# A change to a kernel

A Trainium2 kernel in raw Bass. Each change is traced through the code before it is run; then its result is given, and at the end why.

## The inputs

From the reference program:

~~~python
D_MODEL = 1024
BATCH = 1
SEQ = 512
DEPTH = 1
D_MIX = D_MODEL
ATT_HEADS = 8
ATT_HEAD_DIM = 64
ATT_WIDTH = ATT_HEADS * ATT_HEAD_DIM
DILATED_PATTERNS = ((128, 1), (512, 4), (2048, 16))
Q_BLOCK = 128
ROPE_THETA = 10000.0
GLA_HEADS = 4
GLA_KEY_DIM = 64
GLA_VAL_DIM = 128
GLA_KEY_WIDTH = GLA_HEADS * GLA_KEY_DIM
GLA_VAL_WIDTH = GLA_HEADS * GLA_VAL_DIM
GLA_GATE_RANK = 16
GLA_GATE_NORMALIZER = 16.0
GLA_CHUNK = 64
IN_SPLITS = (ATT_WIDTH, ATT_WIDTH, ATT_WIDTH, GLA_KEY_WIDTH, GLA_KEY_WIDTH,
             GLA_VAL_WIDTH, GLA_VAL_WIDTH, GLA_GATE_RANK)
D_IN = sum(IN_SPLITS)
N_EXPERTS = 32
TOP_K = 4
D_FF = D_MODEL
SWIGLU_LIMIT = 7.0
SWIGLU_ALPHA = 1.702
MOE_BLOCK = 128
NORM_EPS = 1e-6
N_MOD = 6
CHUNK = 64
D_MIX_2 = D_MODEL
D_POOL = D_MIX_2 // 2
POOL_WINDOWS = (2, 4, 8, 16)
N_POOL_GROUPS = len(POOL_WINDOWS)
POOL_GROUP = D_POOL // N_POOL_GROUPS
D_RWKV = D_MIX_2 - D_POOL
RWKV_HEAD = 64
N_RWKV_HEADS = D_RWKV // RWKV_HEAD
DECAY_LORA = 64
def setup_inputs(seed=0):
    out = dict(first_inputs(seed))
    for name, value in second_inputs(seed + 1).items():
        if name != "x":
            out[name + "_2"] = value
    return out
def setup_inputs(seed=0):
    import zlib
    import numpy as np
    out = dict(_drawn_inputs(seed))
    spreads = {}
    factors = {'b_gate_up': 6.79,
     'b_down': 8.0,
     'g_post_ffn': 3.218,
     'pool_scale_2': 3.828,
     'a0_2': 3.377,
     'k_k_2': 7.205,
     'k_a_2': 2.739,
     'gn_gain_2': 3.206,
     'gn_bias_2': 7.855}
    for name, (base, spread) in spreads.items():
        noise = np.random.default_rng([zlib.crc32(name.encode()), seed]).standard_normal(out[name].shape)
        drawn = base * np.exp(spread * noise) if base else spread * noise
        out[name] = __import__('jax').numpy.asarray(drawn.astype(out[name].dtype))
    for name, factor in factors.items():
        out[name] = (out[name] * factor).astype(out[name].dtype)
    return out
~~~

## The kernel

This version passes the check below. Parts that the changes do not touch are left out, as marked.

~~~python
from contextlib import ExitStack
import numpy as np
import concourse.bass as bass
from concourse import mybir
F32 = mybir.dt.float32
F32R = mybir.dt.float32r
I32 = mybir.dt.int32
U32 = mybir.dt.uint32
ALU = mybir.AluOpType
ACT = mybir.ActivationFunctionType
AX = mybir.AxisListType
P = 128
S = 512
NT = S // P
D = 1024
# ... lines 16 to 22 left out
NE, TOPK = 32, 4
SLOTS = 32
QUARTERS = 4
EXTRA = (S * TOPK) // (SLOTS + 1)
NBLK = NE + EXTRA
PLACES = -(-S // SLOTS)
CODES = NE * PLACES
LINE = 32
ENDS = 2 * P
TABLE = ENDS + NE + LINE
# ... lines 33 to 40 left out
PART = CHUNK // QUARTERS
# ... lines 42 to 45 left out
GLU_MAX = float(ALPHA * LIMIT / (1.0 + np.exp(-ALPHA * LIMIT)))
# ... lines 47 to 49 left out
LOG_DECAY = float(np.exp(-0.5))
# ... lines 51 to 100 left out
def count_constant():
    codes, inside = np.arange(CODES), np.arange(P) % SLOTS
# ... lines 103 to 105 left out
def token_constant():
    token = np.arange(S, dtype=np.float32).reshape(NT, P).T
    half = (np.arange(P) // SLOTS).astype(np.float32)
    return np.ascontiguousarray(np.concatenate([token, half[:, None]], 1))
# ... lines 110 to 118 left out
        self.sem, self.n = sem, 0
# ... lines 120 to 129 left out
        self.sb = lambda n, s, dt=F32, at=None: (at or ctx).enter_context(nc.sbuf_tensor(n, s, dt))
        self.sem = lambda n: ctx.enter_context(nc.semaphore(n))
# ... lines 132 to 140 left out
        def sem(name):
            own.append(self.nc.alloc_semaphore(name))
            return own[-1]
        ctx.callback(give_back)
        return sem
    def bank(self, n):
        return self.pp[n // 2][:, (n % 2) * 512:(n % 2) * 512 + 512]
def flat(ap):
    return ap.rearrange("p a b -> p (a b)")
def persistent(k):
    k.ident = k.sb("ident", [P, P])
    k.eps = k.sb("eps", [P, LINE])
    k.dest = k.sb("dest", [P, NT, TOPK], I32)
    k.gates = k.sb("gates", [P, NT, TOPK])
    k.gate_e = k.sb("gate_e", [P, NT, NE])
def routing(k, scope):
    k.top = k.sb("top", [P, NT, 8], at=scope)
    k.onehot = k.sb("onehot", [P, NT, TOPK, NE], at=scope)
    k.slots = k.sb("slots", [P, CODES], I32, at=scope)
    k.lane = k.sb("unit_lane", [P, P], at=scope)
    k.place = k.sb("place", [P, NT, TOPK], at=scope)
# ... lines 162 to 167 stand in the diff
    k.staging = k.nc.alloc_sbuf_tensor_at("staging", [P, STAGED * CHUNK], F32, offset=start)
    k.early = k.staging[:, 0:NT * D_IN + KT * D]
    k.under_w_out = start + 4 * NT * D_IN
    k.w_out = k.early[:, NT * D_IN:].rearrange("p (k n) -> p k n", k=KT)
    k.raw_in = [k.sem(f"raw_in{m}") for m in range(STAGED)]
    k.early_slab = lambda m: k.early[:, m * CHUNK:(m + 1) * CHUNK]
def stage_front(k, front):
    nc, d = k.nc, k.d
    k.sq = k.sb("sq", [P, NSQ - 1, P], at=front)
    k.x = k.sb("x", [P, NT, D], at=front)
    k.gate2 = k.sb("gate2", [P, D], at=front)
    k.mod = k.sb("mod", [P, 4, D], at=front)
    k.proj = k.early[:, 0:NT * D_IN].rearrange("p (t n) -> p t n", t=NT)
    k.log_count = k.sb("log_count", [P, NT, S], at=front)
    k.decay = k.sb("decay", [P, 2, NCH], at=front)
    KW = HG * DK
    scratch = flat(k.x[:])
    by_tile = lambda n: scratch[:, n * NT * KW:(n + 1) * NT * KW].rearrange("p (t n) -> p t n", t=NT)
    la, k.kl, tmp = by_tile(0), by_tile(1), scratch[:, 2 * NT * KW:3 * NT * KW]
# ... lines 187 to 196 left out
    with ExitStack() as ctx:
        sb = lambda n, s, dt=F32: k.sb(n, s, dt, at=ctx)
        sem = k.stage_semaphores(ctx)
# ... lines 200 to 210 left out
        b_row = (k.slots[0:1, :].bitcast(F32), k.onehot[0:1].rearrange("p t c e -> p (t c e)"))
# ... lines 212 to 309 left out
        with nc.Block() as block:
            @block.sync
            def _(sp):
                sp.dma_start(col[:], d["cols_1"]).then_inc(col_in, 16)
                sp.dma_start(k.x[:], d["x"].rearrange("(t p) n -> p t n", p=P)).then_inc(x_in, 16)
                for n, (kind, j, part) in enumerate(items):
                    if (kind, j) == ("in", 3):
                        sp.dma_start(table[:], d["rope"]).then_inc(rope_in, 16)
                        sp.wait_ge(lr_set, 1)
                        sp.dma_start(w_lr[0:RANK + 1, :], d["w_gate_lr"]).then_inc(w_lr_in, 16)
                    if (kind, j) == ("in", NIN - 2):
                        sp.dma_start(k.log_count[:], d["log_count"]).then_inc(rope_in, 16)
                    if n >= 6:
                        kind0, j0, part0 = items[n - 3 if n >= 9 else n - 6]
                        if kind0 == "in":
                            sp.wait_ge(w_ready, j0 + 1)
                        elif kind0 == "shift":
                            sp.wait_ge(shift_done, 2 * j0 + part0 + 1)
                        else:
                            sp.wait_ge(products_done, 2 * (j0 + (HEAD if kind0 == "row" else 0)) + part0 + 1)
                    if kind == "in":
                        w = w_in[:, :, first(j):first(j) + width(j)]
                    else:
                        b = block_of[kind](j)
                        w = w_mod[:, KT // 2 * part:KT // 2 * (part + 1), b * WB:(b + 1) * WB]
                    if n in (3, 4):
                        for t in range(2):
                            sp.dma_start(weights(n)[:, t], w[:, 2 * t:2 * t + 2, :]).then_inc(stage_in[place(n)], 16)
                        continue
                    sp.dma_start(weights(n), w).then_inc(stage_in[place(n)], 16)
            @block.scalar
            def _(act):
# ... lines 342 to 454 left out
            @block.gpsimd
            def _(pool):
                pool.memset(k.mod[:], 0.0).then_inc(mod_zero, 1)
                for n, name in enumerate(("g_post_mix", "g_pre_ffn", "g_post_ffn")):
                    if n:
                        pool.wait_ge(gain_used, n)
                    pool.dma_start(gain[:], row(d[name][0:1, :])).then_inc(gain_in, 16)
            @block.tensor
            def _(pe):
# ... lines 464 to 492 left out
                def project(j, qs=range(KT)):
# ... lines 494 to 496 left out
                    for t in range(NT):
                        if j:
                            pe.wait_ge(proj_done, (j - 1) * NT + t + 1)
                        tt = slice(t * P, (t + 1) * P)
# ... lines 501 to 616 left out
            @block.vector
            def _(dve):
# ... lines 619 to 627 left out
                def products(n, a, first):
                    kind, j, part = items[n]
                    arrived(dve, n)
                    for q in range(KT // 2):
                        w = rows_of(n, q)
                        c = silu_c[:, KT // 2 * part + q:KT // 2 * part + q + 1]
                        for side in range(2):
                            at = slice(side * WB // 2, (side + 1) * WB // 2)
# ... lines 636 to 643 left out
                    dve.sem_inc(products_done, 1)
                def scale_products(half):
                    for part in range(2):
                        products(items.index(("scale", half, part)), acc[:, half, :], None)
                    dve.sem_inc(scale_ready, 1)
                def row_products(b):
# ... lines 650 to 656 left out
                    dve.sem_inc(row_ready, 1)
# ... lines 658 to 662 left out
                def columns(half):
                    part = slice(4 * half, 4 * half + 4)
# ... lines 665 to 692 left out
                def rotate(t):
# ... lines 694 to 704 left out
                    dve.sem_inc(rope_done, 1)
# ... lines 706 to 748 left out
def mixers(k, front):
# ... lines 750 to 755 left out
    halves = [slice(0, DA), slice(DA, P)]
# ... lines 757 to 768 left out
    with ExitStack() as ctx:
        sb = lambda n, s, dt=F32: k.sb(n, s, dt, at=ctx)
        sem = k.stage_semaphores(ctx)
# ... lines 772 to 819 left out
        with nc.Block() as block:
            @block.sync
            def _(sp):
                sp.dma_start(g_gla[:], row(d["g_gla"][0:1, :])).then_inc(gain_in, 16)
                sp.dma_start(k.w_out, d["w_out"].rearrange("(k p) n -> p k n", p=P)).then_inc(k.w_out_in, 16)
                sp.wait_ge(zeros_set, 1)
                sp.dma_start(d["expert_rows"].rearrange("(b p) n -> p b n", p=SLOTS)[:, NE:, :],
                             zeros[0:SLOTS, :].unsqueeze(1).broadcast_to([SLOTS, EXTRA, D])).then_inc(zeros_out, 16)
                sp.wait_ge(zeros_out, 16)
            @block.tensor
            def _(pe):
# ... lines 831 to 874 left out
                def form(t):
                    tt = slice(t * P, (t + 1) * P)
# ... lines 877 to 919 left out
            @block.scalar
            def _(act):
                chain = k.act_chain.on(act)
                def exponent(u):
                    n = (pairs[u // 2][0] + 1) * P
                    act.wait_ge(scores_masked, u + 1)
                    if u >= 2:
                        act.wait_ge(probsT_ps, u - 1)
                    act.activation(probs[:, u % 2, 0:n], scores[:, u % 2, 0:n], ACT.Exp, scale=-1.0,
                                   bias=negmax[:, u:u + 1], accum_out=rowsum[:, u:u + 1]).then_inc(probs_ready, 1)
                def squares(t):
                    act.wait_ge(o_gated, t + 1)
                    if t >= 2:
                        act.wait_ge(o_summed, t - 1)
                    act.activation(square[:, t % 2].rearrange("p (b n) -> p b n", b=2),
                                   k.pp[3][:, :].rearrange("p (b n) -> p b n", b=2)[:, :, 0:2 * DV],
                                   ACT.Square).then_inc(o_squared, 1)
                def copy_inverse(g):
                    i = pairs[g * PER][0]
                    act.wait_ge(inv_ps, g + 1)
                    act.activation(k.catT[:, 0:PER, i * P:(i + 1) * P], by_pair(k.bank(6)), ACT.Copy
                                   ).then_inc(inv_copied, 1)
                for n in range(NP + 3):
                    if n % PER == 2 and n > PER:
                        copy_inverse(n // PER - 1)
                    if n < NP:
                        exponent(2 * n)
                        exponent(2 * n + 1)
                    if 1 <= n <= NP and not by_vector(n - 1):
                        copy_probs(act, n - 1)
                    if n - 1 in OUT_AT:
                        squares(OUT_AT.index(n - 1))
            @block.vector
            def _(dve):
# ... lines 954 to 964 left out
                def invert(g):
                    own = slice(g * HA, (g + 1) * HA)
# ... lines 967 to 1034 left out
def stage_router(k, front):
    nc, d = k.nc, k.d
    with ExitStack() as ctx:
        sb = lambda n, s, dt=F32: k.sb(n, s, dt, at=ctx)
        sem = k.stage_semaphores(ctx)
        turned = k.catT
        h2 = sb("h2", [P, NT, D])
# ... lines 1042 to 1047 left out
        count = sb("count_const", [P, CODES + P + PLACES])
        codes, insides, edges = (count[:, 0:CODES], count[:, CODES:CODES + P], count[:, CODES + P:])
        token = sb("token", [P, NT + 1])
# ... lines 1051 to 1056 left out
        code = sb("code", [P, NT, TOPK])
        at_slot = sb("at_slot", [P, 2, TOPK, P], F32R)
        at_code = sb("at_code", [P, 2, TOPK, CODES], F32R)
# ... lines 1060 to 1069 left out
        x_in = sem("x_back_in")
        o_root = sem("gla_root")
        cat_ready = sem("cat_ready")
        cat_ps = sem("cat_ps")
        catT_ready = sem("catT_ready")
        y_ps = sem("y_ps")
        y_sumsq = sem("y_sumsq")
        x_ready = sem("resid_ready")
        x_sumsq = sem("x_sumsq")
        y_read = sem("y_read")
        h2_ready = sem("h2_ready")
        h2_out = sem("h2_out")
        h2_ps = sem("h2_ps")
        h2T_ready = sem("h2T_ready")
        logits_ps = sem("logits_ps")
        chosen_ready = sem("chosen_ready")
        rank_ps = sem("rank_ps")
        total_ps = sem("total_ps")
        onehots_ready = sem("onehots_ready")
# ... lines 1089 to 1094 stand in the diff
            @block.sync
            def _(sp):
                sp.dma_start(k.x[:], d["x"].rearrange("(t p) n -> p t n", p=P)).then_inc(x_in, 16)
                sp.dma_start(w_router[:], d["router_w"].rearrange("(k p) n -> p k n", p=P)).then_inc(const_in, 16)
                sp.dma_start(b_router[:], row(d["router_b"][0:1, :])).then_inc(const_in, 16)
                sp.dma_start(count[:], d["count"]).then_inc(const_in, 16)
                sp.dma_start(token[:], d["token"]).then_inc(const_in, 16)
                sp.dma_start(d["gate2"], k.gate2[0:1, :]).then_inc(gate2_out, 16)
                def early_chunk(m):
                    chunk = (d["w_gate_up"][m * P:(m + 1) * P, :] if m < KT
                             else d["w_down"][(m - KT) * P:(m - KT + 1) * P, :])
                    sp.dma_start(k.early_slab(m), chunk).then_inc(k.raw_in[m], 16)
                for m in range(UNDER_PROJ):
                    early_chunk(m)
                for t in range(NT):
                    if t == NT - 1:
                        sp.wait_ge(y_ps, NT)
                        for m in range(UNDER_PROJ, EARLY):
                            early_chunk(m)
                    sp.wait_ge(x_ready, t + 1)
                    sp.dma_start(d["x_mixed"][t * P:(t + 1) * P, :], k.x[:, t, :]).then_inc(x_out, 16)
                    sp.wait_ge(h2_ready, t + 1)
                    sp.dma_start(d["h2"][t * P:(t + 1) * P, :], h2[:, t, :]).then_inc(h2_out, 16)
# ... lines 1118 to 1123 stand in the diff
                ones_sq = k.sq[:, ONES, :]
                def turn_cat(t):
                    pe.wait_ge(cat_ready, t + 1)
                    if t >= 2:
                        pe.wait_ge(catT_ready, t - 1)
                    for q in range(KT // 2):
                        mm = pe.transpose(k.bank(t % 2)[:, q * P:(q + 1) * P], k.cat[:, t, q * P:(q + 1) * P], ident)
                    mm.then_inc(cat_ps, 1)
                def project(t, half, parts=(0, 1)):
                    if t >= 2 and half == 0:
                        pe.wait_ge(y_read, t - 1)
                    if half:
                        pe.wait_ge(catT_ready, t + 1)
                    for n in parts:
                        for q in range(half * KT // 2, (half + 1) * KT // 2):
                            mm = pe.matmul(k.pp[1 + t % 2][:, n * 512:(n + 1) * 512],
                                           turned[:, q, t * P:(t + 1) * P],
                                           k.w_out[:, q, n * 512:(n + 1) * 512],
                                           start=(q == 0), stop=(q == KT - 1))
                    if half and parts[-1] == 1:
                        mm.then_inc(y_ps, 1)
                def turn_h2(t):
# ... lines 1146 to 1148 left out
                    for q in range(KT):
                        mm = pe.transpose(k.bank(6 + q // 4)[:, (q % 4) * P:(q % 4 + 1) * P],
                                          h2[:, t, q * P:(q + 1) * P], ident)
# ... lines 1152 to 1170 left out
                def list_slots(t):
                    pe.wait_ge(onehots_ready, t + 1)
                    for c in range(TOPK):
                        mm = pe.matmul(k.bank(2)[:, 0:CODES], at_slot[:, t % 2, c, :], at_code[:, t % 2, c, :],
# ... lines 1175 to 1219 left out
            @block.scalar
            def _(act):
# ... lines 1222 to 1230 left out
                def y_norm(t):
# ... lines 1232 to 1235 left out
                    act.sem_inc(y_sumsq, 1)
                def x_norm(t):
# ... lines 1238 to 1241 left out
                    act.sem_inc(x_sumsq, 1)
# ... lines 1243 to 1261 left out
            @block.vector
            def _(dve):
                chain = k.dve_chain.on(dve)
                over_c = lambda ap: ap.unsqueeze(1).broadcast_to([P, TOPK, NE])
                def residual(t):
# ... lines 1267 to 1270 left out
                    dve.sem_inc(y_read, 1)
                    dve.tensor_tensor(k.x[:, t, :], k.x[:, t, :], scaled[:], ALU.add).then_inc(x_ready, 1)
                def make_h2(t):
                    dve.wait_ge(x_sumsq, t + 1)
                    chain(dve.reciprocal(rstd[:, 1, t:t + 1], rstd[:, 1, t:t + 1]))
                    chain(dve.scalar_tensor_tensor(h2[:, t, :], k.x[:, t, :], rstd[:, 1, t:t + 1],
                                                   k.mod[:, 2, :], ALU.mult, ALU.mult))
                    dve.tensor_tensor(h2[:, t, :], h2[:, t, :], k.mod[:, 1, :], ALU.add).then_inc(h2_ready, 1)
# ... lines 1279 to 1290 left out
                def find_slots(t):
# ... lines 1292 to 1299 left out
                    dve.scalar_tensor_tensor(k.inside[:, t, :], k.place[:, t, :], -float(SLOTS), ranked[:, t, :],
                                             ALU.mult, ALU.add)
                    chain(dve.scalar_tensor_tensor(code[:, t, :], indexf[:, t, 0:TOPK], float(PLACES),
# ... lines 1303 to 1305 left out
                    for c in range(TOPK):
                        dve.tensor_scalar(at_slot[:, t % 2, c, :], insides, k.inside[:, t, c:c + 1], None,
                                          ALU.is_equal)
                        ins = dve.tensor_scalar(at_code[:, t % 2, c, :], codes, code[:, t, c:c + 1],
                                                token[:, t:t + 1], ALU.is_equal, ALU.mult)
# ... lines 1311 to 1337 left out
                total = total_bank[:, 0:NE]
                chain(dve.tensor_tensor(units[:], total.unsqueeze(2).broadcast_to([P, NE, PLACES]),
                                        edges.unsqueeze(1).broadcast_to([P, NE, PLACES]), ALU.is_gt))
                chain(dve.tensor_reduce(cnt[:, 0, :], units[:], AX.X, ALU.add))
                chain(dve.tensor_scalar(cnt[:, 0, :], cnt[:, 0, :], 1.0, None, ALU.max))
                chain(dve.tensor_tensor_scan(cnt[:, 1, :], ones[:], cnt[:, 0, :], 0.0, ALU.mult, ALU.add))
                dve.tensor_tensor(k.base[:], cnt[:, 1, :], cnt[:, 0, :], ALU.subtract)
                chain(dve.tensor_tensor(cmp[:, 0, :], cnt[:, 1, :], token[:, 0:1].broadcast_to([P, NE]),
                                        ALU.is_le))
                dve.tensor_reduce(col[:, 0:1], cmp[:, 0, :], AX.X, ALU.add)
                chain(dve.tensor_tensor(cmp[:, 1, :], cmp[:, 0, :], cnt[:, 0, :], ALU.mult))
                chain(dve.tensor_reduce(col[:, 2:3], cmp[:, 1, :], AX.X, ALU.add))
                dve.tensor_scalar(col[:, 0:1], col[:, 0:1], float(NE - 1), None, ALU.min)
                chain(dve.tensor_tensor(col[:, 3:4], token[:, 0:1], col[:, 2:3], ALU.subtract))
                dve.tensor_scalar(unit_lane[:], insides, col[:, 0:1], None, ALU.is_equal)
                chain(dve.tensor_scalar(col[:, 3:4], col[:, 3:4], float(PLACES - 1), None, ALU.min))
                dve.scalar_tensor_tensor(col[:, 1:2], col[:, 0:1], float(PLACES), col[:, 3:4], ALU.mult, ALU.add
                                         ).then_inc(plan_ready, 1)
                dve.tensor_scalar(k.table[:, ENDS:ENDS + NE], cnt[0:1, 1, :], -1.0, None, ALU.add)
# ... lines 1357 to 1364 stand in the diff
BY_DVE = slice(0, 2 * PART)
BY_ACT = slice(2 * PART, 3 * PART)
def stage_experts(k):
    nc, d = k.nc, k.d
    with ExitStack() as ctx:
        sb = lambda n, s, dt=F32: k.sb(n, s, dt, at=ctx)
        sem = k.stage_semaphores(ctx)
        sb("places", [P, STAGED * CHUNK])
        staging = k.staging
        ring = sb("ring", [P, RING, CHUNK - PART])
# ... lines 1375 to 1388 stand in the diff
        hidden = glu
        raw_in = k.raw_in
        bias_in = sem("bias_in")
        bias_set = sem("bias_set")
        bias_high = sem("bias_high")
        bias_ready = sem("bias_ready")
# ... lines 1395 to 1404 stand in the diff
        rows_ps = sem("rows_ps")
        rowsT_ready = sem("rowsT_ready")
        chunk_in = sem("chunk_in")
        dve_filled = sem("dve_filled")
        act_filled = sem("act_filled")
        chunk_done = sem("chunk_done")
        lin_ready = sem("lin_ready")
        glu_ready = sem("glu_ready")
        hidden_ready = sem("hidden_ready")
        turned_ps = sem("hidden_turned_ps")
        hT_ready = sem("hiddenT_ready")
        y_read = sem("expert_y_read")
        y_due = sem("expert_y_due")
        y_free = sem("expert_y_free")
        y_seen = sem("expert_y_seen")
        y_out = sem("expert_y_out")
        last_out = sem("expert_last_out")
        gate_diff = sem("gate_diff")
        gate_exp = sem("gate_exp")
        def units_on(eng):
            return eng.value_load(k.table[0:1, TABLE - 1:TABLE], min_val=NE, max_val=NBLK)
        def expert_on(eng, i):
            return eng.value_load(k.table[0:1, bass.ds(i, 1)], min_val=0, max_val=NE - 1)
        def after(eng, sem, n):
            if not isinstance(n, int) or n > 0:
                eng.wait_ge(sem, n)
        def staged(i, e, c, first, size):
            at = (e * CHUNKS + c) % STAGED * CHUNK + first
            return staging[:, bass.ds(at, size)]
# ... lines 1434 to 1436 left out
        def store_of(n):
            return d["expert_rows"][bass.ds(n, SLOTS), :].rearrange("r (c n) -> c r n", c=QUARTERS)
        with nc.Block() as block:
            @block.sync
            def _(sp):
                up = lambda e, q: d["w_gate_up"][(e * KT + q) * P:(e * KT + q + 1) * P, :]
                down = lambda e, m: d["w_down"][(e * 4 + m) * P:(e * 4 + m + 1) * P, :]
                def free(c, last):
                    if c < KT:
                        sp.wait_ge(chunk_done, last * CHUNKS + (c + 1))
                    else:
                        sp.wait_ge(chunk_done, last * CHUNKS + (CHUNKS + c + 1))
                def arrived(m):
                    sp.wait_ge(raw_in[m % STAGED], 16 * (m // STAGED + 1))
                    sp.sem_inc(chunk_in, 1)
                for c in range(QUARTERS):
                    sp.dma_start(raw_bias[c * NE:(c + 1) * NE, :], d["b_gate_up"][:, c * PART:(c + 1) * PART]
                                 ).then_inc(bias_in, 16)
                sp.dma_start(quarter[:], d["quarters"]).then_inc(quarter_in, 16)
                for m in range(EARLY - AHEAD):
                    arrived(m)
                for m in range(EARLY, NE * CHUNKS):
                    e, c = m // CHUNKS, m % CHUNKS
                    old = m - STAGED
                    if old >= 0:
                        if old % CHUNKS == 0 or old == 0:
                            of = old // CHUNKS
                            last = sp.value_load(k.table[0:1, ENDS + of:ENDS + of + 1], min_val=0, max_val=NBLK - 1)
                        free(old % CHUNKS, last)
                    sp.dma_start(staging[:, m % STAGED * CHUNK:(m % STAGED + 1) * CHUNK],
                                 up(e, c) if c < KT else down(e, c - KT)).then_inc(raw_in[m % STAGED], 16)
                    arrived(m - AHEAD)
                for m in range(NE * CHUNKS - AHEAD, NE * CHUNKS):
                    arrived(m)
# ... lines 1471 to 1491 stand in the diff
                    after(pool, y_out, 16 * n)
                    pool.sem_inc(y_due, 1)
                    pool.tensor_copy(leaving[:], y[:]).then_inc(y_free, 1)
# ... lines 1495 to 1506 stand in the diff
                move_rows(3)
                gather(4, landing, 0, rows_in)
                store_rows(0)
                with pool.Fori(2, units) as i:
                    move_rows(i + 2)
                    gather(i + 3, landing, 0, rows_in)
                    store_rows(i - 1)
                end = pool.value_load(k.table[0:1, TABLE - 2:TABLE - 1], min_val=NE - 1, max_val=NBLK - 1)
                pool.wait_ge(y_read, end + 1)
                pool.sem_inc(y_due, 1)
                pool.dma_start(store_of(end * SLOTS), y[:]).then_inc(last_out, 16)
                pool.wait_ge(rows_in, 16 * units + 16)
                pool.wait_ge(y_out, 16 * end)
                pool.sem_inc(y_seen, 1)
                pool.wait_ge(last_out, 16)
            @block.tensor
            def _(pe):
# ... lines 1524 to 1530 stand in the diff
                    mm.then_inc(rows_ps, 1)
                def add_bias(i):
                    pe.wait_ge(pick_ready, i + 1)
                    first = not (isinstance(i, int) and i == 0)
                    if first:
                        pe.wait_ge(lin_ready, i)
                        pe.wait_ge(glu_ready, i)
                    for part in range(2):
                        mm = pe.matmul(k.bank(0), pick[:], bias[:, part, :], start=first and part == 0,
                                       stop=not first and part == 1, skip_group_check=True)
                    mm.then_inc(pick_used, 1)
                def up(i, e, qs=range(KT)):
                    first = isinstance(i, int) and i == 0
                    for q in qs:
                        if q == 0:
                            pe.wait_ge(rowsT_ready, i + 1)
                        filled(pe, i, q)
                        row = slice(q // 2 * SLOTS, (q // 2 + 1) * SLOTS)
                        for c in range(QUARTERS):
# ... lines 1550 to 1560 left out
                def down(n, i, e):
                    for m in range(4):
# ... lines 1563 to 1566 left out
                        for b in range(2):
                            for c in range(QUARTERS):
# ... lines 1569 to 1581 left out
                pe.sem_inc(chunk_done, CHUNKS - KT)
# ... lines 1583 to 1593 left out
                pe.sem_inc(chunk_done, KT)
                down(end, units, NE - 1)
            @block.scalar
            def _(act):
# ... lines 1598 to 1612 left out
                def rows_turned(i, done):
                    act.wait_ge(rows_ps, i + 1)
                    after(act, chunk_done, done)
                    act.activation(rowsT[:].rearrange("p b n -> p (b n)"), k.bank(6)[:, 0:2 * P], ACT.Copy
                                   ).then_inc(rowsT_ready, 1)
                def read_y(n, done):
                    act.wait_ge(chunk_done, done)
# ... lines 1620 to 1629 left out
                act.sem_inc(act_filled, CHUNKS - KT)
# ... lines 1631 to 1651 left out
                act.sem_inc(act_filled, KT - AHEAD_FILLED)
# ... lines 1653 to 1658 left out
            @block.vector
            def _(dve):
# ... lines 1661 to 1667 left out
                def linear(i):
                    dve.wait_ge(chunk_done, i * CHUNKS + KT)
                    if isinstance(i, int):
# ... lines 1671 to 1680 left out
                def pick_expert(i):
                    after(dve, pick_used, i)
                    dve.tensor_scalar(pick[:], quarter[:], k.lane[:, bass.ds(i, 1)], None, ALU.mult
# ... lines 1684 to 1698 left out
                dve.sem_inc(dve_filled, CHUNKS - KT)
# ... lines 1700 to 1720 left out
                dve.sem_inc(dve_filled, KT - AHEAD_FILLED)
# ... lines 1722 to 1736 left out
                chain(dve.scalar_tensor_tensor(flat(k.dest[:]), first, float(SLOTS), flat(k.inside[:]), ALU.mult,
# ... lines 1738 to 1762 left out
def stage_second(k):
    nc, d = k.nc, k.d
    k.cols = k.sb("cols", [P, 2 * LINE])
# ... lines 1766 to 1774 left out
    part = lambda f: z2[:, f:f + 4, 1:S + 1]
# ... lines 1776 to 1783 left out
    at = lambda f, size: spent[:, f * (S + 1):f * (S + 1) + size]
# ... lines 1785 to 1789 left out
    with ExitStack() as ctx:
        sb = lambda n, s, dt=F32: k.sb(n, s, dt, at=ctx)
        sem = k.stage_semaphores(ctx)
# ... lines 1793 to 1825 left out
        choice_in = [[sem(f"choice_in{t}_{half}") for half in range(2)] for t in range(NT)]
# ... lines 1827 to 1867 left out
        with nc.Block() as block:
            @block.sync
            def _(sp):
                for m in range(3):
                    sp.dma_start(b_down[m * NE:(m + 1) * NE, :], d["b_down"]).then_inc(b_in, 16)
                w = d["w_in_2"].rearrange("(k p) n -> p k n", p=P)
                def load(n):
                    f = tiles[n]
                    if n >= 3:
                        sp.wait_ge(w_ready, n - 2)
                    sp.dma_start(stage[:, n % 3], w[:, :, f * P:(f + 1) * P]).then_inc(stage_in[n % 3], 16)
                def load_x(t):
                    sp.dma_start(k.x[:, t, :], d["x_mixed"][t * P:(t + 1) * P, :]).then_inc(x_in[t], 16)
                load(0)
                sp.dma_start(k.gate2[:], row(d["gate2"])).then_inc(gate2_in, 16)
                sp.wait_ge(choice_in[0][1], 32)
                load_x(0)
                sp.dma_start(gain, row(d["norm_gain_2"][0:1, :])).then_inc(gain_in, 16)
                sp.wait_ge(choice_in[1][1], 32)
                load_x(1)
                sp.dma_start(k.cols[:, 0:NCOL], d["cols"]).then_inc(small_in, 16)
                sp.wait_ge(choice_in[2][1], 32)
                load_x(2)
                load_x(3)
                load(1)
                load(2)
                sp.dma_start(k.sq[:, BLOCK, :], d["square"][:, BLOCK, :]).then_inc(tri_in, 16)
                sp.dma_start(flat(k.sq[:, KEPT:, :]), d["tri"].rearrange("p m n -> p (m n)")).then_inc(tri_in, 16)
                sp.dma_start(inv[:], d["pool_inverse"]).then_inc(small_in, 16)
                sp.dma_start(w_pool[:], d["pool_w_2"].rearrange("g c n -> c g n")).then_inc(small_in, 16)
                sp.dma_start(w_lora[0:64, :], d["w_up_2"]).then_inc(lora_in, 16)
                sp.dma_start(w_lora[64:128, :], d["a_up_2"]).then_inc(lora_in, 16)
                for n in range(3, NF2):
                    load(n)
            @block.tensor
            def _(pe):
                def low_rank(i, j, rows):
                    pe.matmul(side_bank(i), w_lora[rows, j * P:(j + 1) * P], z2[rows, LR_F, 1:S + 1],
# ... lines 1906 to 1953 left out
                for n in range(NF2):
                    if n == 2:
                        pe.wait_ge(lora_in, 32)
                        pe.wait_ge(mixed, 1)
                        for j in range(4):
                            low_rank(RATE + j, j, slice(64, P))
                    if n == 4:
                        pe.wait_ge(tanh_ready, 1)
                        for j in range(4):
                            pe.wait_ge(rate_ready, j + 1)
                            low_rank(SIGW + j, j, slice(0, 64))
# ... lines 1965 to 1993 left out
            @block.scalar
            def _(act):
# ... lines 1996 to 2019 left out
                def sigmoid(out, i, c, done):
                    act.wait_ge(side_ps, i + 1)
                    act.activation(out, side_bank(i), ACT.Sigmoid, bias=k.cols[:, c:c + 1]).then_inc(done, 1)
# ... lines 2023 to 2091 left out
            @block.gpsimd
            def _(pool):
                chain = k.pool_chain.on(pool)
                for t in range(NT):
                    for c in range(TOPK):
                        pool.indirect_dma_start(
                            out=choices[t][:, c, :], out_offset=None, in_=d["expert_rows"],
                            in_offset=bass.IndirectOffsetOnAxis(ap=k.dest[:, t, c:c + 1], axis=0)
                        ).then_inc(choice_in[t][c // 2], 16)
                chain(pool.memset(sums[:], 0.0))
                pool.wait_ge(small_in, 48)
                for g, w in enumerate(WINDOWS):
                    u = z2[:, U_A + g, 1:S + 1]
                    pool.wait_ge(z_ready, arrival[U_A + g] + 1)
                    chain(pool.tensor_copy(sums[:, 0, 16:], u))
                    for n in range(g + 1):
                        s = 1 << n
                        chain(pool.tensor_tensor(sums[:, (n + 1) % 2, 16:], sums[:, n % 2, 16:],
                                                 sums[:, n % 2, 16 - s:16 + S - s], ALU.add))
                    src = sums[:, (g + 1) % 2, 16:]
                    if g:
                        pool.wait_ge(side_ps, POOL + g)
                    pool.tensor_scalar(pooled[:, 16:], src[:, 16:], 1.0 / w, None, ALU.mult)
                    chain(pool.tensor_tensor(pooled[:, 0:16], src[:, 0:16], inv[:, g, :], ALU.mult))
                    pool.tensor_tensor(pooled[:], pooled[:], u, ALU.subtract).then_inc(pooled_ready, 1)
                    pool.wait_ge(pooled_ready, g + 1)
                pool.wait_ge(pair_ready, 4)
                pool.wait_ge(decay_ready, 3)
                chain(pool.tensor_copy(k.last[:], k.rho[:, :, CH - 1:S:CH]))
                for j in range(4):
                    pool.tensor_tensor(k.kappa[:, j, :], k.kappa[:, j, :], grow[:, j, :], ALU.mult)
                for j in range(4):
                    ins = pool.tensor_tensor(k.rho[:, j, :], k.rho[:, j, :], r[:, j, :], ALU.mult)
                chain(ins)
            @block.vector
            def _(dve):
# ... lines 2128 to 2151 left out
                def h_low(t):
                    for part in range(2):
                        dve.wait_ge(hT_high, 2 * t + part + 1)
                        own = (slice(4 * part, 4 * part + 4), slice(t * P, (t + 1) * P))
# ... lines 2156 to 2209 left out
                rest = slice(2 * NE, 3 * NE)
# ... lines 2211 to 2268 left out
def stage_rwkv(k):
# ... lines 2270 to 2272 left out
    halves = [slice(0, CH), slice(CH, P)]
    with ExitStack() as ctx:
        sb = lambda n, s, dt=F32: k.sb(n, s, dt, at=ctx)
        sem = k.stage_semaphores(ctx)
# ... lines 2277 to 2291 left out
        at = lambda f: spent[:, f * (S + 1):f * (S + 1) + 4 * S]
# ... lines 2293 to 2309 left out
        chunk = lambda c: slice(c * CH, (c + 1) * CH)
        kappa_of = lambda rows, j, c: k.kappa[rows, j, chunk(c)]
        rho_of = lambda rows, j, c: k.rho[rows, j, chunk(c)]
        beta_of = lambda rows, j, c: k.beta[rows, j, chunk(c)]
        alpha_of = lambda rows, j, c: k.alpha[rows, c, j, :]
# ... lines 2315 to 2323 left out
        tokens = lambda t: slice(t * P, (t + 1) * P)
        def two_banks(n, part=0):
            own = slice(part * 4 * CH, (part + 1) * 4 * CH)
# ... lines 2327 to 2374 left out
        with nc.Block() as block:
            @block.sync
            def _(sp):
                w = d["w_out_2"].rearrange("(k p) n -> p k n", p=P)
                sp.dma_start(w_first[:], w[:, 0:4, :]).then_inc(w_first_in, 16)
                sp.wait_ge(solved_ps, NT)
                sp.dma_start(w_second, w[:, 4:8, :]).then_inc(w_second_in, 16)
                sp.dma_start(gain, row(d["final_gain_2"][0:1, :])).then_inc(gain_in, 16)
                for t in range(NT):
                    sp.wait_ge(final_ready, t + 1)
                    sp.dma_start(d["out"][t * P:(t + 1) * P, :], final[:, t % 2, :]).then_inc(out_done[t % 2], 16)
                for n in range(2):
                    sp.wait_ge(out_done[n], 8 * NT)
            @block.tensor
            def _(pe):
# ... lines 2390 to 2418 left out
                def gather(t):
                    for m in range(4):
                        for half in range(2):
                            for side in range(2):
                                mm = pe.matmul(k.bank(2 * t + half)[halves[side], (4 + m) * CH:(5 + m) * CH],
                                               solveT[halves[half], t, m, side, :],
                                               p[halves[half], t, side, m, :], start=True, stop=True)
                    mm.then_inc(x_ps, 1)
                def by_chunk(out, left, right, t):
                    for h in range(HR):
                        for rows in halves:
                            mm = pe.matmul(out[rows, h * CH:(h + 1) * CH], left[rows, t, h, :], right(rows, t, h),
# ... lines 2431 to 2438 left out
                for t in range(NT):
# ... lines 2440 to 2457 left out
                    spread(2, product[:, 2 * (t % 2)],
                           lambda rows, m, half: heads(k.v_tok[:, t, :])[rows, head(m, half), :])
                    alpha_by_half(t)
                    pe.wait_ge(dve_read, 4 * t + 3)
                    by_chunk(k.bank(6), product[:, 2 * (t % 2) + 1:2 * (t % 2) + 2],
                             lambda rows, _, h: k.v_tok[rows, t, h * CH:(h + 1) * CH], 0).then_inc(prod_ps, 1)
# ... lines 2464 to 2470 left out
                for s in range(NL):
                    for t in range(NT):
# ... lines 2473 to 2475 left out
                        spread(t, level[:, t], lambda rows, m, half: solve[rows, t, m, half, :]).then_inc(p_ps, 1)
                    for t in range(NT):
                        pe.wait_ge(p_ready, NT * s + t + 1)
                        if s < NL - 1:
                            gather(t)
                        else:
                            for m in range(4):
                                for side in range(2):
                                    at = (2 * m + side) * CH
                                    for rows in halves:
                                        mm = pe.matmul(k.bank(2 * t)[rows, at:at + CH], p[rows, t, side, m, :],
                                                       solveT[rows, t, m, side, :], start=True, stop=True)
# ... lines 2488 to 2502 left out
                for t in range(NT):
                    pe.wait_ge(solved_low, t + 1)
                    pe.wait_ge(solved_high, t + 1)
                    for h in range(HR):
                        for rows in halves:
                            mm = pe.matmul(pairs(k.pp[t][rows, h * P:(h + 1) * P]), out_sa[rows, t, h, :],
                                           solved[rows, t, :, h, :], start=True, stop=True)
# ... lines 2510 to 2524 left out
                def outer(c, left, right, start, stop):
                    rows = halves[c % 2]
                    for h in range(HR):
                        mm = pe.matmul(k.bank(4 + c % 2)[halves[h % 2], h // 2 * CH:(h // 2 + 1) * CH],
                                       left[rows, c // 2, h * CH:(h + 1) * CH], right(rows, h),
# ... lines 2530 to 2532 left out
                def with_v(c):
                    outer(c, kappa_tok, lambda rows, h: k.v_tok[rows, c // 2, h * CH:(h + 1) * CH], True, False)
# ... lines 2535 to 2545 left out
                for c in range(NCH):
# ... lines 2547 to 2563 left out
                    outer(c, beta_tok, lambda rows, h: sa[rows, h * CH:(h + 1) * CH], False, True
# ... lines 2565 to 2590 left out
            @block.scalar
            def _(act):
# ... lines 2593 to 2643 left out
            @block.vector
            def _(dve):
# ... lines 2646 to 2728 left out
                for c in range(NCH):
                    t, rows = c // 2, halves[c % 2]
                    dve.wait_ge(sa_ps, c + 1)
                    dve.tensor_tensor(by_parity(heads(sa[rows, :])), two_banks(0)[rows],
                                      by_parity(solved[rows, t, 0]), ALU.add).then_inc(sa_ready, 1)
# ... lines 2734 to 2739 left out
                    y = by_parity(heads(y_v[rows, t, :]))
                    dve.tensor_tensor(y, y, two_banks(1)[rows], ALU.add).then_inc(y_read, 1)
# ... lines 2742 to 2790 left out
def kernel(**inputs):
# ... lines 2792 to 2794 left out
    arrays = {
# ... lines 2796 to 2798 left out
        "w_gate_up": a["w_gate_up"][0].reshape(NE, KT, P, QUARTERS, GLU, 2).transpose(
            0, 1, 2, 3, 5, 4).reshape(NE * KT * P, CHUNK),
        "w_down": a["w_down"][0].reshape(NE, 4, 2, P, QUARTERS, GLU).transpose(0, 1, 3, 4, 2, 5).reshape(
            NE * 4 * P, CHUNK),
        "b_gate_up": a["b_gate_up"][0].reshape(NE, QUARTERS, GLU, 2).transpose(0, 1, 3, 2).reshape(NE, QUARTERS * PART),
# ... lines 2804 to 2810 left out
        "token": token_constant(),
# ... lines 2812 to 2821 left out
    for n, v in arrays.items():
        v = np.ascontiguousarray(v)
        sent["in_" + n] = v
        dram[n] = nc.dram_tensor("in_" + n, v.shape, mybir.dt.from_np(v.dtype), kind="ExternalInput").ap()
    dram["out"] = nc.dram_tensor("out", [S, D], F32, kind="ExternalOutput").ap()
    dram["h2"] = nc.dram_tensor("h2_rows", [S, D], F32, kind="Internal").ap()
    dram["expert_rows"] = nc.dram_tensor("expert_rows", [NBLK * SLOTS, D], F32, kind="Internal").ap()
    dram["x_mixed"] = nc.dram_tensor("x_mixed", [S, D], F32, kind="Internal").ap()
    dram["gate2"] = nc.dram_tensor("gate2_row", [1, D], F32, kind="Internal").ap()
# ... lines 2831 to 2833 left out
~~~

## The check

Each version is built for the chip and then run in the instruction-level simulator with its race detector on. The run must end, and the outputs must be finite and agree with the reference within bounds. A version can fail by a data race, a semaphore race, a deadlock, NaN or inf, wrong values, a read of memory that it has not written, or a refusal by the build. The simulator fills memory that was never written with NaN and refuses most reads of bytes that still belong to an earlier tile.

## Change 1, to the kernel above

~~~diff
--- before.py
+++ after.py
@@ -162,6 +162,18 @@
     k.inside = k.sb("inside", [P, NT, TOPK], at=scope)
     k.base = k.sb("base", [P, NE], at=scope)
     k.table = k.sb("table", [1, TABLE], I32, at=scope)
+    k.slot = k.sb("slot", [P, LINE], I32, at=scope)
+    k.y = k.sb("y_rows", [P, D // QUARTERS], at=scope)
+    k.first_in = k.sem("first_rows_in")
+    k.slot_ready = k.sem("slot_ready")
+    k.slot_seen = k.sem("slot_seen")
+def gather_rows(k, pool, i, code, out, at, done):
+    pool.tensor_copy(k.slot[:, at:at + 1], k.slots[:, code]).then_inc(k.slot_ready, 1)
+    pool.wait_ge(k.slot_ready, i + 1)
+    pool.sem_inc(k.slot_seen, 1)
+    pool.indirect_dma_start(
+        out=out[:], out_offset=None, in_=k.d["h2"].rearrange("t (c n) -> (t c) n", c=QUARTERS),
+        in_offset=bass.IndirectOffsetOnAxis(ap=k.slot[:, at:at + 1], axis=0)).then_inc(done, 16)
 def early_weights(k, weights):
     start = k.nc.sbuf_base
     k.sb("first_places", [P, NT * D_IN + KT * D], at=weights)
@@ -1089,6 +1101,7 @@
         slots_ps = sem("slots_ps")
         plan_ready = sem("plan_ready")
         plan_ps = sem("plan_ps")
+        slots_ready = sem("slots_ready")
         rank_bank = lambda t: k.bank((1, 3)[t % 2])
         total_bank = k.bank(4)
         with nc.Block() as block:
@@ -1118,6 +1131,11 @@
                 sp.wait_ge(h2_out, 16 * NT)
                 sp.wait_ge(gate2_out, 16)
                 sp.wait_ge(x_out, 16 * NT)
+            @block.gpsimd
+            def _(pool):
+                pool.wait_ge(h2_out, 16 * NT)
+                pool.wait_ge(slots_ready, 1)
+                gather_rows(k, pool, 0, slice(0, 1), k.y, 1, k.first_in)
             @block.tensor
             def _(pe):
                 ident = k.ident[:]
@@ -1357,8 +1375,9 @@
                 dve.tensor_copy(k.table[:, TABLE - 1:TABLE], cnt[0:1, 1, NE - 1:NE])
                 dve.tensor_scalar(k.table[:, TABLE - 2:TABLE - 1], cnt[0:1, 1, NE - 1:NE], -1.0, None, ALU.add)
                 dve.wait_ge(slots_ps, NT)
-                dve.tensor_scalar(k.slots[:], k.bank(2)[:, 0:CODES], float(QUARTERS), token[:, NT:NT + 1], ALU.mult,
-                                  ALU.add)
+                for part in (slice(0, 1), slice(1, CODES)):
+                    dve.tensor_scalar(k.slots[:, part], k.bank(2)[:, part], float(QUARTERS), token[:, NT:NT + 1],
+                                      ALU.mult, ALU.add).then_inc(slots_ready, 1)
                 dve.wait_ge(plan_ps, 1)
                 dve.tensor_copy(k.lane[:], k.bank(5)[:, 2 * P:3 * P])
                 dve.tensor_copy(k.table[:, 0:2 * P], k.bank(5)[0:1, 0:2 * P])
@@ -1375,14 +1394,13 @@
         bias = sb("bias", [P, 2, PART], F32R)
         quarter = sb("quarter", [P, P])
         pick = sb("pick", [P, P], F32R)
-        slot = sb("slot", [P, LINE], I32)
+        y = k.y
         landing = sb("rows_landing", [P, D // QUARTERS])
         rows = sb("rows", [P, D // QUARTERS])
         rowsT = sb("rowsT", [P, 2, P])
         lin = k.bank(1)[:, 0:GLU]
         glu = sb("glu", [P, GLU])
         hT = sb("hiddenT", [P, 2, P])
-        y = sb("y_rows", [P, D // QUARTERS])
         leaving = sb("rows_leaving", [P, D // QUARTERS])
         gsum = sb("gsum", [P, LINE])
         raw_bias = ring[:, RING - 1, 0:PART]
@@ -1395,10 +1413,8 @@
         quarter_in = sem("quarter_in")
         pick_ready = sem("pick_ready")
         pick_used = sem("pick_used")
-        slot_ready = sem("slot_ready")
-        slot_seen = sem("slot_seen")
         rows_in = sem("rows_in")
-        first_in = [sem(f"first_rows{m}_in") for m in range(2)]
+        second_in = sem("second_rows_in")
         rows_here = sem("rows_here")
         rows_free = sem("rows_free")
         rows_moved = sem("rows_moved")
@@ -1471,21 +1487,15 @@
             @block.gpsimd
             def _(pool):
                 units = units_on(pool)
-                by_quarter = d["h2"].rearrange("t (c n) -> (t c) n", c=QUARTERS)
                 def gather(i, out, at, done):
                     code = pool.value_load(k.table[0:1, bass.ds(i + P, 1)], min_val=0, max_val=CODES - 1)
-                    pool.tensor_copy(slot[:, at:at + 1], k.slots[:, bass.ds(code, 1)]).then_inc(slot_ready, 1)
-                    pool.wait_ge(slot_ready, i + 1)
-                    pool.sem_inc(slot_seen, 1)
-                    pool.indirect_dma_start(
-                        out=out[:], out_offset=None, in_=by_quarter,
-                        in_offset=bass.IndirectOffsetOnAxis(ap=slot[:, at:at + 1], axis=0)).then_inc(done, 16)
+                    gather_rows(k, pool, i, bass.ds(code, 1), out, at, done)
                 def move_rows(i):
                     pool.wait_ge(rows_in, 16 * i - 16)
                     pool.wait_ge(rows_ps, i)
                     pool.sem_inc(rows_free, 1)
                     pool.tensor_copy(rows[:], landing[:]).then_inc(rows_here, 1)
-                    pool.wait_ge(rows_here, i + 1)
+                    pool.wait_ge(rows_here, i - 1)
                     pool.sem_inc(rows_moved, 1)
                 def store_rows(n):
                     pool.wait_ge(y_read, n + 1)
@@ -1495,12 +1505,8 @@
                     pool.wait_ge(y_free, n + 2)
                     pool.sem_inc(y_seen, 1)
                     pool.dma_start(store_of(n * SLOTS), leaving[:]).then_inc(y_out, 16)
-                gather(0, y, 1, first_in[0])
-                gather(1, rows, 2, first_in[1])
+                gather(1, rows, 2, second_in)
                 gather(2, landing, 0, rows_in)
-                for m in range(2):
-                    pool.wait_ge(first_in[m], 16)
-                    pool.sem_inc(rows_here, 1)
                 move_rows(2)
                 gather(3, landing, 0, rows_in)
                 pool.sem_inc(y_free, 1)
@@ -1524,7 +1530,10 @@
                 units = units_on(pe)
                 ident = k.ident[:]
                 def turn_rows(i, src=rows):
-                    pe.wait_ge(rows_here, i + 1)
+                    if isinstance(i, int) and i < 2:
+                        pe.wait_ge((k.first_in, second_in)[i], 16)
+                    else:
+                        pe.wait_ge(rows_here, i - 1)
                     after(pe, rowsT_ready, i)
                     for b in range(2):
                         mm = pe.transpose(k.bank(6)[:, b * P:(b + 1) * P], src[:, b * P:(b + 1) * P], ident)
~~~

### Trace

1. Hunks in order.
 - `routing`: adds `k.slot` [128,32] I32 (128 B per partition), `k.y` [128,256] F32 (1024 B), semaphores `first_in`, `slot_ready`, `slot_seen`, and helper `gather_rows`.
 - Router semaphores: adds `slots_ready`.
 - Router block: a new Pool program waits on `h2_out` and `slots_ready`, then gathers unit 0 into `k.y`.
 - Router DVE: the `k.slots` write is split into columns 0:1 and 1:512, each incrementing `slots_ready`.
 - Experts buffers: local `slot` and `y_rows` go; `y = k.y`.
 - Experts semaphores: two slot semaphores and the `first_in` list go; `second_in` comes.
 - Experts Pool: `gather` calls `gather_rows`; `move_rows` waits for `rows_here` at i-1; gather 0 and the loop that waited on `first_in` go.
 - Experts PE: `turn_rows` waits on `first_in` or `second_in` for 0 and 1, and on `rows_here` at i-1 otherwise.

2. Allocation. Is `k.y` or `k.slot` laid over anything live? Both come from the same scope as `k.slots`, which already lives from `stage_front` (its `b_row` uses it) to the experts. The growth is 1152 B, a multiple of 128. `early_weights` takes `start = k.nc.sbuf_base`, so an earlier allocation moves `staging` with it. The experts' `places` reservation loses the same bytes from its own stage's buffers. The full SBUF total cannot be formed from the printed sizes; growth is small. The names `slot`, `y_rows`, `slot_ready` and `slot_seen` are removed from the experts, so none of those is declared twice.

3. Is code 0 the right slot column for unit 0? Formerly the code came from `k.table[0:1, P]`. In the plan, `cnt[:, 0, :]` is raised to at least 1, so the scan gives `cnt[:, 1, 0] >= 1`. On partition 0 the token is 0: `cnt[:, 1, :] <= 0` is false for all 32 experts, so `col0 = 0`, `col2 = 0`, `col3 = min(0-0, 15) = 0`, and `col1 = 0*PLACES + 0 = 0`. The code is 0 for any routing, and `slice(0, 1)` names the same column.

4. The split on DVE. `dve.wait_ge(slots_ps, NT)` precedes both parts, so bank 2 is complete. Part 0 reads bank column 0 with the pointer scalar `token[:, NT:NT+1]`, part 1 reads columns 1 to 511; the union is all 512. Each has one PSUM tensor input and writes I32 to SBUF, as the undivided one did. Neither reads the other's output and the columns they write are disjoint, so DVE needs no wait between them. Values are token*4 plus the quarter, below 2048, exact in FP32 and in bounds for the [2048,256] view of `h2`.

5. Can Pool pass `slots_ready >= 1` too early? The two increments come from DVE instructions. The Trainium skill's PSUM page calls the VectorE queue strict FIFO and says that engine-attached updates fire on completion. The first increment belongs to column 0. Pool's `tensor_copy` reads only that column, while part 1 writes columns 1 onward: disjoint bytes. The second increment leaves the count at 2 and no printed line needs 2. `y_read` in this stage likewise ends at 4 though the printed PE wait reaches only `t - 1 = 2`. Closed by the increment's attachment to part 0.

6. Is `h2` in DRAM when the gather reads it? SP stores four tiles, each adding 16 to `h2_out`; Pool waits for 64, the full sum, so no partial completion of one store can satisfy it. That agrees with the Trainium skill's DMA page, by which only the full increment means the data has landed. SP's own wait on 64 remains. Nothing shown makes SP, DVE or PE wait on Pool in this stage, so the new program cannot form a cycle.

7. The helper. Trip 0: `slot_ready` goes to 1 and the wait asks for 1; the indirect DMA then reads `k.slot[:, 1:2]`. Trip 1, in the experts, uses column 2 and asks for 2; trip 2 uses column 0 and asks for 3. `slot_ready` must survive the stage boundary: it comes from `k.sem`, entered in the kernel's context, not from `stage_semaphores`. In the loop, `gather(i + 3, ...)` reuses column 0 after `move_rows(i + 2)`, whose `rows_in` wait is 16*(i+2)-16. For i=2 that is 48, the completed gathers 2, 3 and 4, so the offsets of gather 4 are read before gather 5 replaces them.

8. Does the block's end leave the first DMA unsafe? Its target `k.y`, offsets `k.slot`, source `h2` and semaphore `first_in` all outlive the router scope. PE waits `first_in >= 16` before the first transpose, the full increment of its only DMA.

9. Waits removed from Pool. Earlier Pool waited for both first gathers and raised `rows_here` by 2. Could `move_rows(2)` now overwrite `rows` while gather 1 writes it? It waits for `rows_in >= 16` and `rows_ps >= 2`. The second `rows_ps` increment follows PE's transpose of unit 1, which follows `second_in >= 16`. Pool is therefore ordered after the DMA through PE. For `y`, the expert output write follows a PE `chunk_done`, itself after unit 0's transposes and `first_in`. Pool's copy into `leaving` follows `y_read >= 1`. Both closed.

10. New counts on `rows_here`. `move_rows(2)` raises it to 1 and waits for 1; `move_rows(3)` gives 2 and waits for 2; loop i=2 moves unit 4, gives 3, waits for 3. At i = units-1 unit units+1 is moved and the count is units. PE for unit 2 waits for 1, unit 3 for 2, unit 4 for 3. Each wait is met by exactly its own copy, and a stale `rows` cannot satisfy it, since the count before unit i's copy is i-2.

11. Does PE reach units 0 and 1 with Python integers? The test `isinstance(i, int) and i < 2` depends on the calls, which are left out. A register value of 1 would wait only for `rows_here >= 0`. The printed Pool side peels `store_rows(0)` and PE peels unit 0 by integer in `add_bias` and `up`; the calls themselves do not settle this in print. No printed line contradicts integer calls.

12. Weighing. Every changed count agrees, the constant code is proven, and the removed waits are replaced through PE. The riskiest new access is Pool's early gather into `k.y` across the stage boundary, closed by `pool.wait_ge(h2_out, 16 * NT)`, `slots_ready` and PE's `first_in` wait. Residual doubts are the unseen calls of `turn_rows` and the added 1152 B and semaphores in earlier stages. The forecast is a pass.

Verdict before the run: it passes the check (chance of passing: 83 in 100).

### Result

The version passed the check. It also gave the right result on a Trainium2 chip.

## Why change 1 passed

A near version deadlocked:

~~~text
DeadlockException: Deadlock detected!
simulate(): machine quiescent with 6 timeline(s) still parked — deadlock:
  Core 0: PL waits for an instruction of its own.
  The program has branches, so an instruction said to be still to come may never run.
  Core 0: PL is stuck at I-6404 (EventSemaphore, just before kernel.py:1491): rows_here (Sem139) is 1 and must be >= 3. PL I-6428 (TensorCopy, kernel.py:1497) would add 1, but comes 11 instructions after this wait, on the same engine; 1 more instruction would add to it.
[cut]
~~~

From that version to this one:

~~~diff
--- before.py
+++ after.py
@@ -1496,5 +1496,5 @@
                     pool.sem_inc(rows_free, 1)
                     pool.tensor_copy(rows[:], landing[:]).then_inc(rows_here, 1)
-                    pool.wait_ge(rows_here, i + 1)
+                    pool.wait_ge(rows_here, i - 1)
                     pool.sem_inc(rows_moved, 1)
                 def store_rows(n):
~~~

The likeliest place to break was the numbering of `rows_here`. Change 1 deletes the loop that waited on `first_in[m]` and added 2 to that semaphore, so only the copies in `move_rows` raise it. The first copy is for unit 2 and brings it to 1. The version that passes asks for that with `pool.wait_ge(rows_here, i - 1)`: 1 for unit 2, 2 for unit 3, 3 for unit 4. PE uses the same count for units from 2 on, and takes `first_in` or `second_in` at 16 for units 0 and 1.

The near version differs only in `pool.wait_ge(rows_here, i + 1)`. In `move_rows(2)` that asks for 3 while the count is 1, as the message says: "is 1 and must be >= 3". The next increment, I-6428, stands 11 instructions later on the same Pool queue, behind the wait.

The removed loop had also ordered the first gathers before Pool's copy. `pool.wait_ge(rows_ps, i)` now carries that: 2 for unit 2, after PE has turned unit 1.

The deciding rule comes from the code and the message: a wait cannot be met by an increment that follows it on its own in-order queue. The version that passes also gave the right result on the chip.

The trace in hindsight. Step 10 decided it, with step 9 for the ordering the deleted waits had given. Its counts recompute: 1, 2, 3, and `units` after the last loop trip.

Step 2 is false in "The experts' `places` reservation loses the same bytes": `sb("places", [P, STAGED * CHUNK])` is unchanged. What leaves that stage is `slot` and `y_rows`, 128 + 1024 = 1152 B.

Step 11 rested on left-out calls of `turn_rows`, and step 9's path from `chunk_done` to the write of `y` runs through left-out lines. Step 3 takes the left-out plan matmul as carrying code 0 to the table. The result settles the doubts about those calls, the space and the semaphores for this version.

To carry over. When a change deletes increments of a semaphore, recount every remaining wait on it from zero, and first check a wait that sits on the same queue as the increments it needs. For each wait deleted with them, name the other wait that now orders the same buffer.
